# A change to a kernel

A Trainium2 kernel in Tile for eight cores. Each change is traced through the code before it is run; then its result is given, and at the end why.

## The inputs

From the reference program:

~~~python
D_MODEL = 1024
BATCH = 1
SEQ = 256
DEPTH = 1
PLE_DIM = 256
ATTN_HEADS = 8
HEAD_DIM = 64
ATTN_WIDTH = ATTN_HEADS * HEAD_DIM
MOBA_BLOCK = 256
MOBA_TOPK = 3
Q_CHUNK = 128
REL_BUCKETS = 32
REL_MAX_DIST = 128
SSM_WIDTH = 512
SSM_GROUP = 16
SSM_GROUPS = SSM_WIDTH // SSM_GROUP
SSM_STATE = 64
DT_MIN = 1e-3
DT_MAX = 1e-1
IN_SIZES = (ATTN_WIDTH, ATTN_WIDTH, ATTN_WIDTH, ATTN_WIDTH,
            SSM_WIDTH, SSM_WIDTH,
            D_MODEL, D_MODEL)
IN_WIDTH = sum(IN_SIZES)
IN_SPLITS = tuple(int(s) for s in np.cumsum(IN_SIZES)[:-1])
DEEPNORM_ALPHA = (2.0 * DEPTH) ** 0.25
DEEPNORM_BETA = (8.0 * DEPTH) ** -0.25
LN_EPS = 1e-5
kernel_name = "moba_s5_gated_hybrid_deepnorm"
_drawn_inputs = setup_float32
def setup_float32(seed: int = 0) -> dict:
    key = jax.random.key(0)
    ks = jax.random.split(key, 20)
    f32 = jnp.float32
    def nrm(k, shape, scale):
        return scale * jax.random.normal(k, shape, f32)
    n = jnp.arange(SSM_STATE, dtype=f32)
    return {
        'x': nrm(ks[0], (BATCH, SEQ, D_MODEL), 1.0),
        'p': nrm(ks[1], (DEPTH, BATCH, SEQ, PLE_DIM), 1.0),
        'w_in': nrm(ks[2], (DEPTH, D_MODEL, IN_WIDTH), D_MODEL ** -0.5),
        'w_attn_proj': nrm(ks[3], (DEPTH, ATTN_WIDTH, D_MODEL), ATTN_WIDTH ** -0.5),
        'w_ssm_proj': nrm(ks[4], (DEPTH, SSM_WIDTH, D_MODEL), SSM_WIDTH ** -0.5),
        'w_out': nrm(ks[5], (DEPTH, D_MODEL, D_MODEL), DEEPNORM_BETA * D_MODEL ** -0.5),
        'ssm_a_re': -0.5 * jnp.exp(nrm(ks[6], (DEPTH, SSM_GROUPS, SSM_STATE), 0.05)),
        'ssm_a_im': math.pi * n + nrm(ks[7], (DEPTH, SSM_GROUPS, SSM_STATE), 0.01),
        'ssm_log_dt': jax.random.uniform(ks[8], (DEPTH, SSM_GROUPS), f32,
                                         math.log(DT_MIN), math.log(DT_MAX)),
        'ssm_b_re': nrm(ks[9], (DEPTH, SSM_GROUPS, SSM_STATE, SSM_GROUP), (2 * SSM_GROUP) ** -0.5),
        'ssm_b_im': nrm(ks[10], (DEPTH, SSM_GROUPS, SSM_STATE, SSM_GROUP), (2 * SSM_GROUP) ** -0.5),
        'ssm_c_re': nrm(ks[11], (DEPTH, SSM_GROUPS, SSM_GROUP, SSM_STATE), SSM_STATE ** -0.5),
        'ssm_c_im': nrm(ks[12], (DEPTH, SSM_GROUPS, SSM_GROUP, SSM_STATE), SSM_STATE ** -0.5),
        'ssm_d': nrm(ks[13], (DEPTH, SSM_WIDTH), 1.0),
        'w_glu': nrm(ks[14], (DEPTH, SSM_WIDTH, 2 * SSM_WIDTH), SSM_WIDTH ** -0.5),
        'w_ple_gate': nrm(ks[15], (DEPTH, D_MODEL, D_MODEL), D_MODEL ** -0.5),
        'w_ple_proj': nrm(ks[16], (DEPTH, PLE_DIM, D_MODEL), PLE_DIM ** -0.5),
        'ln_g': 1.0 + nrm(ks[17], (DEPTH, D_MODEL), 0.02),
        'ln_b': nrm(ks[18], (DEPTH, D_MODEL), 0.02),
        'rel_bias': nrm(ks[19], (REL_BUCKETS, ATTN_HEADS), 0.5),
    }
def setup_float32(seed=0):
    import zlib
    import numpy as np
    out = dict(_drawn_inputs(seed))
    spreads = {}
    factors = {'ssm_a_re': 64.0,
     'ssm_a_im': 64.0,
     'ssm_log_dt': 64.0,
     'ssm_b_re': 64.0,
     'ssm_b_im': 64.0,
     'ssm_c_re': 64.0,
     'ssm_c_im': 64.0,
     'ln_g': 8.237,
     'ln_b': 8.331,
     'rel_bias': 4.79}
    for name, (base, spread) in spreads.items():
        noise = np.random.default_rng([zlib.crc32(name.encode()), seed]).standard_normal(out[name].shape)
        drawn = base * np.exp(spread * noise) if base else spread * noise
        out[name] = __import__('jax').numpy.asarray(drawn.astype(out[name].dtype))
    for name, factor in factors.items():
        out[name] = (out[name] * factor).astype(out[name].dtype)
    return out
def setup_inputs():
    return {k: jnp.asarray(v).astype(jnp.bfloat16) for k, v in setup_float32(0).items()}
~~~

## The kernel

This version passes the check below.

~~~python
import math
import numpy as np
import ml_dtypes
from concourse import mybir
import concourse.bass as bass
BF = mybir.dt.bfloat16
F32 = mybir.dt.float32
AF = mybir.ActivationFunctionType
OP = mybir.AluOpType
AX = mybir.AxisListType
PSUM = bass.MemoryType.PSUM
L = 8
NCH = 256 // L
NL = L + 1
NE = NL + 1
NI = NE + NCH
MAGIC = 12582912.0
NEG = -1.0e30
ALPHA = 2.0 ** 0.25
LN_EPS = 1e-5
GROUPS = [list(range(8))]
def input_shard_spec():
    r = ("core_a", "core_b", "hbm")
    return {
        "w_attn_proj": (None, None, r),
        "w_ssm_proj": (None, None, r),
        "w_out": (None, None, r),
        "w_ple_gate": (None, None, r),
        "w_ple_proj": (None, None, r),
        "ssm_a_re": (None, r, None),
        "ssm_a_im": (None, r, None),
        "ssm_log_dt": (None, r),
        "ssm_b_re": (None, r, None, None),
        "ssm_b_im": (None, r, None, None),
        "ssm_c_re": (None, r, None, None),
        "ssm_c_im": (None, r, None, None),
        "ssm_d": (None, r),
        "ln_g": (None, r),
        "ln_b": (None, r),
    }
def _bucket(d):
    if d < 16:
        return d
    return min(31, 16 + int(math.log(d / 16.0) / math.log(8.0) * 16))
def _onehot():
    oh = np.zeros((33, 512), np.float32)
    for e in range(2):
        for m in range(256):
            dist = 255 - e - 2 * m
            oh[_bucket(dist) if dist >= 0 else 32, 256 * e + m] = 1.0
    return oh.astype(ml_dtypes.bfloat16)
def kernel(tc, ins, outs):
    nc = tc.nc
    out = outs[0]
    oh_d = nc.inline_tensor(_onehot(), name="oh_d")
    with tc.sbuf_pool(name="sb", bufs=1) as sb, tc.tile_pool(name="pw", bufs=1, space=PSUM) as pwp, tc.tile_pool(
        name="ps", bufs=7, space=PSUM
    ) as pp, tc.manual_schedule():
        def T(shape, dt, name):
            return sb.tile(shape, dt, name=name)
        def P(name, dt=F32):
            return pp.tile([128, 512 if dt == F32 else 1024], dt, name=name, tag="ps")
        V, S, G, PE = nc.vector, nc.scalar, nc.gpsimd, nc.tensor
        dma = nc.sync.dma_start
        ld = T([128, 4], BF, "ld")
        ar = T([128, 2], BF, "ar")
        ai = T([128, 2], BF, "ai")
        xs = T([128, 2, 1024], BF, "xs")
        xv = ins["x"].rearrange("o (p e) n -> p (o e) n", e=2)
        s0 = ins["ssm_log_dt"][:, :]
        dma(out=ar[:], in_=ins["ssm_a_re"].rearrange("o (q h) p -> (o h p) q", h=2))
        dma(out=ld[:], in_=s0.to_broadcast([128, 4]))
        dma(out=xs[:, 0], in_=xv[:, 0])
        dma(out=xs[:, 1], in_=xv[:, 1])
        onehot = T([33, 512], BF, "onehot")
        bri = T([128, 2, 2, 16], BF, "bri")
        pid = nc.sync.partition_id()
        wv = ins["w_in"].rearrange("o (p k) (s n) -> p (o k) s n", p=128, n=512)
        wgv = ins["w_in"].rearrange("o (p k) n -> p (o k) n", p=128)
        wu = T([128, 8, 64], BF, "wu")
        dma(out=wu[:], in_=wv[:, :, 4, bass.ds(64 * pid, 64)])
        cri = T([64, 2, 64], BF, "cri")
        rb = T([33, 8], BF, "rb")
        dma(out=cri[:, 0], in_=ins["ssm_c_re"].rearrange("o g c p -> (o g c) p"))
        dma(out=cri[:, 1], in_=ins["ssm_c_im"].rearrange("o g c p -> (o g c) p"))
        warm = T([128, 512], BF, "warm")
        V.memset(warm[:], 0.0)
        ones = T([1, 128], BF, "ones")
        V.memset(ones[:], 1.0)
        pwarm = pwp.tile([128, 512], F32, name="pwarm")
        def heat(n, N=512):
            for _ in range(n):
                PE.matmul(pwarm[:, 0:N], warm[:, 0:128], warm[:, 0:N], start=True, stop=True)
        wsm = T([1, 2], F32, "wsm")
        def preload(f):
            S.activation(wsm[:, 0:1], warm[0:1, 0:1], f)
        preload(AF.Exp)
        pidv = nc.vector.partition_id()
        off2 = T([128, 2, NI], F32, "off2")
        V.memset(off2[:, 0], 0.25)
        V.memset(off2[:, 1], 0.0)
        epst = T([128, 1], F32, "epst")
        V.memset(epst[:], 4 * LN_EPS)
        ct = T([128, 2, 2, 32], F32, "ct")
        V.memset(ct[:], 0.0)
        kt = T([128, 4, 2, 2, 32], BF, "kt")
        V.memset(kt[:], 0.0)
        bmk = T([128, 2, 2, 32], BF, "bmk")
        V.memset(bmk[:], 0.0)
        z2 = T([128, 4, 224], BF, "z2")
        V.memset(z2[:], 0.0)
        rho = T([128, 2, 2, NCH], F32, "rho")
        V.memset(rho[:], 0.0)
        G.dma_start(out=ai[:], in_=ins["ssm_a_im"].rearrange("o (q h) p -> (o h p) q", h=2))
        idxs = T([128, 2, NI], F32, "idxs")
        G.iota(idxs[:, :, 0:NE], pattern=[[0, 2], [1, NE]], base=0, channel_multiplier=0, allow_small_or_imprecise_dtypes=True)
        G.iota(idxs[:, :, NE:], pattern=[[0, 2], [L, NCH]], base=L, channel_multiplier=0, allow_small_or_imprecise_dtypes=True)
        ident_t = T([128, 128], BF, "ident_t")
        G.memset(ident_t[:], 1.0)
        G.affine_select(out=ident_t[:], in_=ident_t[:], pattern=[[-1, 128]], compare_op=OP.is_equal, fill=0.0, base=0, channel_multiplier=1)
        ident = ident_t[:]
        G.dma_start(out=bri[:, 0], in_=ins["ssm_b_re"].rearrange("o (q h) p c -> (o h p) q c", h=2))
        G.dma_start(out=bri[:, 1], in_=ins["ssm_b_im"].rearrange("o (q h) p c -> (o h p) q c", h=2))
        G.memset(rb[32:33, :], NEG)
        G.dma_start(out=rb[0:32, :], in_=ins["rel_bias"][:, :])
        nid = T([128, 128], BF, "nid")
        G.tensor_scalar(out=nid[:], in0=ident, scalar1=-1.0, scalar2=None, op0=OP.mult)
        anti_t = T([128, 128], BF, "anti_t")
        G.memset(anti_t[:], 1.0)
        G.affine_select(out=anti_t[:], in_=anti_t[:], pattern=[[1, 128]], compare_op=OP.is_equal, fill=0.0, base=-127, channel_multiplier=1)
        anti = anti_t[:]
        G.tensor_copy(
            out=z2[:, :, 96:128].rearrange("p g (e c) -> p g e c", e=2),
            in_=ident.rearrange("p (e g c) -> p g e c", e=2, g=4),
        )
        def win(t, sec):
            dma(out=t, in_=wv[:, :, sec, bass.ds(64 * pid, 64)])
        wqk = T([128, 8, 2, 64], BF, "wqk")
        wz = T([128, 8, 2, 64], BF, "wz")
        wvv = T([128, 8, 64], BF, "wvv")
        wg = T([128, 2, 8, 128], BF, "wg")
        wglu = T([128, 4, 2, 64], BF, "wglu")
        wat = T([128, 4, 128], BF, "wat")
        wss = T([128, 4, 128], BF, "wss")
        wpg = T([128, 8, 128], BF, "wpg")
        dsk = T([64, 1], BF, "dsk")
        win(wqk[:, :, 0], 0)
        win(wqk[:, :, 1], 1)
        dma(out=dsk[:], in_=ins["ssm_d"].rearrange("o c -> c o"))
        dma(out=onehot[:], in_=oh_d[:, :])
        win(wvv[:], 2)
        win(wz[:, :, 1], 5)
        win(wz[:, :, 0], 3)
        for s in range(2):
            dma(
                out=wglu[:, :, s],
                in_=ins["w_glu"].rearrange("o (p k) (s n) -> p (o k) s n", p=128, s=2)[:, :, s, bass.ds(64 * pid, 64)],
            )
        tz = T([128, 384], BF, "tz")
        db = T([1, 512], BF, "db")
        lgl = T([1, 2, 128], BF, "lgl")
        og = T([64, 2, 128], BF, "og")
        ogg = [T([128, 4, 128], BF, f"ogg{h}") for h in range(2)]
        gy = T([128, 128], BF, "gy")
        gyg = [T([128, 4, 128], BF, f"gyg{h}") for h in range(2)]
        y2 = T([128, 2, 128], BF, "y2")
        y2g = [T([128, 4, 128], BF, f"y2g{h}") for h in range(2)]
        mx = T([128, 2, 128], BF, "mx")
        mxg = [T([128, 8, 128], BF, f"mxg{h}") for h in range(2)]
        st = [T([128, 6], F32, f"st{h}") for h in range(2)]
        stg = [T([128, 8, 6], F32, f"stg{h}") for h in range(2)]
        yo = [T([128, 128], BF, f"yo{h}") for h in range(2)]
        yog = [T([128, 8, 128], BF, f"yog{h}") for h in range(2)]
        with tc.collective(
            replica_groups=GROUPS,
            shared_outs=[t[:] for t in [*ogg, *gyg, *y2g, *mxg, *stg, *yog]],
            sems=12,
        ) as cc:
            nsem = [0]
            def exchange(dst, src, pat, **sizes):
                s = cc.sems[nsem[0]]
                nsem[0] += 1
                inc = cc.remote_dma_broadcast_einops(dst, src, remote_sem=s, repeat=pat, sizes=sizes or None)
                cc.wait_inc(s, inc, acquire=[dst])
            heat(6)
            dt = T([128, 2], F32, "dt")
            for h in range(2):
                S.activation(dt[64 * h : 64 * h + 64], ld[64 * h : 64 * h + 64, h::2], AF.Exp)
            lr = T([128, 2], F32, "lr")
            tt = T([128, 2], F32, "tt")
            mag = T([128, 2, NE], F32, "mag")
            tn = T([128, 2, 2, NI], F32, "tn")
            rn = T([128, 2, 2, NI], F32, "rn")
            fr_ = T([128, 2, 2, NI], F32, "fr_")
            trig = T([128, 2, 2, NI], F32, "trig")
            den = T([128, 2], F32, "den")
            den2 = T([128, 2], F32, "den2")
            den3 = T([128, 2], F32, "den3")
            rden = T([128, 2], F32, "rden")
            iv = T([128, 2, 2], F32, "iv")
            V.tensor_tensor(out=lr[:], in0=dt[:], in1=ar[:], op=OP.mult)
            V.scalar_tensor_tensor(out=tt[:], in0=dt[:], scalar=1.0 / (2 * math.pi), in1=ai[:], op0=OP.mult, op1=OP.mult)
            V.tensor_tensor(out=den[:], in0=ar[:], in1=ar[:], op=OP.mult)
            V.tensor_tensor(out=den2[:], in0=ai[:], in1=ai[:], op=OP.mult)
            for q in range(2):
                S.activation(mag[:, q], idxs[:, 0, 0:NE], AF.Exp, scale=lr[:, q : q + 1])
            preload(AF.Sin)
            V.scalar_tensor_tensor(out=tn[:, 0], in0=idxs[:], scalar=tt[:, 0:1], in1=off2[:], op0=OP.mult, op1=OP.add)
            V.scalar_tensor_tensor(out=tn[:, 1], in0=idxs[:], scalar=tt[:, 1:2], in1=off2[:], op0=OP.mult, op1=OP.add)
            rbh = T([33, 8], BF, "rbh")
            V.tensor_tensor(out=den3[:], in0=den[:], in1=den2[:], op=OP.add)
            V.tensor_scalar(out=rn[:], in0=tn[:], scalar1=MAGIC, scalar2=MAGIC, op0=OP.add, op1=OP.subtract)
            V.reciprocal(out=rden[:], in_=den3[:])
            V.tensor_tensor(out=fr_[:], in0=tn[:], in1=rn[:], op=OP.subtract)
            V.tensor_tensor(out=iv[:, 0], in0=ar[:], in1=rden[:], op=OP.mult)
            V.tensor_tensor(out=iv[:, 1], in0=ai[:], in1=rden[:], op=OP.mult)
            S.activation(trig[:], fr_[:], AF.Sin, scale=6.283185)
            G.tensor_copy(out=rho[:, :, :, 1:], in_=mag[:, :, L : L + 1].unsqueeze(1).to_broadcast([128, 2, 2, NCH - 1]))
            for h in range(2):
                G.tensor_copy(out=bmk[64 * h : 64 * h + 64, :, :, 16 * h : 16 * h + 16], in_=bri[64 * h : 64 * h + 64])
            xT = T([128, 8, 256], BF, "xT")
            heat(2, 128)
            pts = [[P(f"xt{a}{b}", BF) for b in range(2)] for a in range(2)]
            for a in range(2):
                for kk in range(8):
                    PE.transpose(pts[a][kk // 4][:, (kk % 4) * 128 : (kk % 4) * 128 + 128], xs[:, a, kk::8], ident)
            def xcopy(eng, a, b):
                o = xT[:, 4 * b : 4 * b + 4, 128 * a : 128 * a + 128]
                i_ = pts[a][b][:, 0:512].rearrange("p (k t) -> p k t", k=4)
                if eng is S:
                    S.copy(o, i_)
                else:
                    eng.tensor_copy(out=o, in_=i_)
            xcopy(V, 0, 0)
            xcopy(V, 0, 1)
            V.tensor_copy(out=rbh[:, 0:1], in_=rb[:, bass.ds(pidv, 1)])
            xcopy(S, 1, 0)
            spm = T([128, 2, 2, NCH], F32, "spm")
            S.copy(spm[:, 0], trig[:, :, 1, NE:])
            S.activation(spm[:, 1], trig[:, :, 1, NE:], AF.Copy, scale=-1.0)
            E = T([128, 2, 2, NE], F32, "E")
            V.tensor_tensor(out=E[:], in0=trig[:, :, :, 0:NE], in1=mag[:].unsqueeze(2).to_broadcast([128, 2, 2, NE]), op=OP.mult)
            wp = T([128, 4, 2, L, 16], BF, "wp")
            def wprod(eng, n):
                b_, e_ = ((0, 0), (1, 1), (1, 0), (0, 1))[n]
                eng.tensor_tensor(
                    out=wp[:, n],
                    in0=bri[:, b_].unsqueeze(2).to_broadcast([128, 2, L, 16]),
                    in1=E[:, :, e_, 0:L].unsqueeze(3).to_broadcast([128, 2, L, 16]),
                    op=OP.mult,
                )
            wprod(V, 0)
            xcopy(V, 1, 1)
            for n in range(1, 4):
                wprod(V, n)
            dl = T([128, 2, 2, NL], F32, "dl")
            g1 = T([128, 2, 2, NL], F32, "g1")
            g2 = T([128, 2, 2, NL], F32, "g2")
            ep = T([128, 3, 2, NL], F32, "ep")
            G.tensor_tensor(out=dl[:], in0=E[:, :, :, 1:], in1=E[:, :, :, 0:NL], op=OP.subtract)
            G.tensor_tensor(out=g1[:], in0=dl[:], in1=iv[:, 0].unsqueeze(2).unsqueeze(3).to_broadcast([128, 2, 2, NL]), op=OP.mult)
            G.tensor_tensor(out=g2[:], in0=dl[:], in1=iv[:, 1].unsqueeze(2).unsqueeze(3).to_broadcast([128, 2, 2, NL]), op=OP.mult)
            G.tensor_tensor(out=ep[:, 0], in0=g1[:, :, 0], in1=g2[:, :, 1], op=OP.add)
            G.tensor_tensor(out=ep[:, 1], in0=g1[:, :, 1], in1=g2[:, :, 0], op=OP.subtract)
            G.tensor_tensor(out=ep[:, 2], in0=g2[:, :, 0], in1=g1[:, :, 1], op=OP.subtract)
            pb = P("pb")
            PE.matmul(pb[0:1, 0:512], rbh[:, 0:1], onehot[:], start=True, stop=True)
            u2 = T([128, 128], BF, "u2")
            pu = P("pu")
            for e in range(2):
                for k in range(8):
                    PE.matmul(
                        pu[64 - 64 * e : 128 - 64 * e, 0:128],
                        wu[:, k],
                        xT[:, k, e * 128 : e * 128 + 128],
                        start=(k == 0),
                        stop=(k == 7),
                        tile_position=(0, 64 - 64 * e),
                    )
            S.copy(u2[:], pu[:, 0:128])
            pc = P("pc")
            for ri in range(2):
                for e in range(2):
                    PE.matmul(
                        pc[64 * e : 64 * e + 64, ri * 64 : ri * 64 + 64],
                        cri[:, ri],
                        ident[0:64, 0:64],
                        start=True,
                        stop=True,
                        tile_position=(0, 64 * e),
                    )
            pw = [P("pw0"), P("pw1")]
            def w1t(ri):
                for q in range(2):
                    o = pw[ri][:, q * 128 : q * 128 + 128]
                    PE.matmul(o, wp[:, 2 * ri, q].rearrange("p l c -> p (l c)"), ident, start=True, stop=False)
                    PE.matmul(o, wp[:, 2 * ri + 1, q].rearrange("p l c -> p (l c)"), nid[:] if ri == 0 else ident, start=False, stop=True)
            w1t(0)
            p8 = P("p8")
            for g in range(4):
                for l in range(0, L, 2):
                    PE.matmul(
                        p8[:, g * NCH : g * NCH + NCH],
                        z2[:, g, 96 - 16 * l : 224 - 16 * l],
                        u2[:, 3 - l // 2 :: 4],
                        start=(l == 0),
                        stop=(l == L - 2),
                    )
            w1t(1)
            w1 = T([128, 2, 2, 128], BF, "w1")
            u8 = T([128, 4, NCH], BF, "u8")
            pcv = pc[:, 0:128].rearrange("p (r q h c) -> p r q h c", r=2, q=2, h=2)
            for h in range(2):
                S.copy(ct[64 * h : 64 * h + 64, 0, :, 16 * h : 16 * h + 16], pcv[64 * h : 64 * h + 64, 0, :, h])
                S.activation(ct[64 * h : 64 * h + 64, 1, :, 16 * h : 16 * h + 16], pcv[64 * h : 64 * h + 64, 1, :, h], AF.Copy, scale=-1.0)
            S.copy(w1[:, 0].rearrange("p q s -> p (q s)"), pw[0][:, 0:256])
            S.copy(u8[:].rearrange("p g k -> p (g k)"), p8[:, 0:128])
            S.copy(w1[:, 1].rearrange("p q s -> p (q s)"), pw[1][:, 0:256])
            S.copy(db[:], pb[0:1, 0:512])
            preload(AF.Gelu)
            sdb = db[0:1, 0:1]
            dma(out=tz[:], in_=bass.AP(sdb.tensor, sdb.offset, [sdb.ap[0], (1, 128), (1, 384)]))
            dma(out=wg[:, 1], in_=wgv[:, :, bass.ds(4096 + 128 * pid, 128)])
            dma(out=wss[:], in_=ins["w_ssm_proj"].rearrange("o (p k) n -> p (o k) n", p=128))
            pqk = P("pqk")
            def qk(ks):
                for k in ks:
                    PE.matmul(pqk[:, 0:256], wqk[:, k].rearrange("p s n -> p (s n)"), xT[:, k], start=(k == 0), stop=(k == 7))
            pS = P("pS")
            for ri in range(2):
                for q in range(2):
                    for h in range(2):
                        PE.matmul(
                            pS[64 * h : 64 * h + 64, (ri * 2 + q) * NCH : (ri * 2 + q + 1) * NCH],
                            w1[:, ri, q, 64 * h : 64 * h + 64],
                            u8[:, 2 * q + h],
                            start=True,
                            stop=True,
                            tile_position=(0, 64 * h),
                        )
            qk(range(8))
            qT = T([64, 256], BF, "qT")
            kT = T([64, 256], BF, "kT")
            ca = T([128, 4, NL, 2, 32], BF, "ca")
            def cprod(eng, n):
                c_, e_ = ((0, 0), (1, 1), (0, 2), (1, 0))[n]
                eng.tensor_tensor(
                    out=ca[:, n],
                    in0=ct[:, c_].unsqueeze(1).to_broadcast([128, NL, 2, 32]),
                    in1=ep[:, e_].rearrange("p q l -> p l q").unsqueeze(3).to_broadcast([128, NL, 2, 32]),
                    op=OP.mult,
                )
            cprod(V, 0)
            cprod(G, 1)
            cprod(G, 3)
            cprod(V, 2)
            dd = T([64, 64], BF, "dd")
            G.tensor_tensor(out=dd[:], in0=ident[0:64, 0:64], in1=dsk[:].to_broadcast([64, 64]), op=OP.mult)
            cosb = trig[:, :, 0, NE:].unsqueeze(1).to_broadcast([128, 2, 2, NCH])
            pSv = pS[:, 0:128].rearrange("p (r q k) -> p r q k", r=2, q=2)
            r1 = T([128, 2, 2, NCH], F32, "r1")
            r2 = T([128, 2, 2, NCH], F32, "r2")
            sr = T([128, 2, 2, NCH], F32, "sr")
            gg = T([128, 2, 2, NCH], F32, "gg")
            V.tensor_tensor(out=r1[:], in0=pSv, in1=cosb, op=OP.mult)
            V.tensor_tensor(out=r2[:], in0=pSv[:, ::-1], in1=spm[:], op=OP.mult)
            V.tensor_tensor(out=sr[:], in0=r1[:], in1=r2[:], op=OP.add)
            V.tensor_tensor_scan(
                out=gg[:].rearrange("p r q k -> p (r q k)"),
                data0=rho[:].rearrange("p r q k -> p (r q k)"),
                data1=sr[:].rearrange("p r q k -> p (r q k)"),
                initial=0.0,
                op0=OP.mult,
                op1=OP.add,
            )
            h1 = T([128, 2, 2, NCH], F32, "h1")
            h2 = T([128, 2, 2, NCH], F32, "h2")
            hh = T([128, 2, 2, NCH], BF, "hh")
            V.tensor_tensor(out=h1[:], in0=gg[:], in1=cosb, op=OP.mult)
            V.tensor_tensor(out=h2[:], in0=gg[:, ::-1], in1=spm[:], op=OP.mult)
            V.tensor_tensor(out=hh[:], in0=h1[:], in1=h2[:], op=OP.subtract)
            pz = P("pz")
            def zz(ks):
                for k in ks:
                    PE.matmul(pz[:, 0:256], wz[:, k].rearrange("p s n -> p (s n)"), xT[:, k], start=(k == 0), stop=(k == 7))
            S.activation(qT[:], pqk[0:64, 0:256], AF.Copy, scale=0.125)
            S.copy(kT[:], pqk[64:128, 0:256])
            wpp = T([128, 2, 128], BF, "wpp")
            pin = T([128, 2, 256], BF, "pin")
            pv = P("pv")
            for a in range(2):
                for k in range(8):
                    PE.matmul(pv[:, a * 64 : a * 64 + 64], xT[:, k, a * 128 : a * 128 + 128], wvv[:, k], start=(k == 0), stop=(k == 7))
            pk = [P("pk0"), P("pk1")]
            for n in range(4):
                for m in range(2):
                    for q in range(2):
                        r0 = 64 * m + 32 * q
                        PE.matmul(
                            pk[m][r0 : r0 + 32, 32 * (1 - m) : 256].rearrange("p (l c) -> p l c", c=32),
                            bmk[:, n // 2, q],
                            ca[:, n, 0 : 7 + m, q],
                            start=(n == 0),
                            stop=False,
                            tile_position=(0, r0),
                            skip_group_check=True,
                        )
            for m in range(2):
                for q in range(2):
                    r0 = 64 * m + 32 * q
                    PE.matmul(
                        pk[m][r0 : r0 + 32, 32 * (1 - m) : 32 * (2 - m)],
                        ident[0:64, 32 * q : 32 * q + 32],
                        dd[:, 32 * q : 32 * q + 32],
                        start=False,
                        stop=True,
                        tile_position=(0, r0),
                        skip_group_check=True,
                    )
            ktv = kt[:].rearrange("p s e q c -> p (s e) q c")
            for m in range(2):
                for q in range(2):
                    r0 = 64 * m + 32 * q
                    o = ktv[r0 : r0 + 32, 1 - m :, q]
                    i_ = pk[m][r0 : r0 + 32, 32 * (1 - m) : 256].rearrange("p (l c) -> p l c", c=32)
                    if m == 1:
                        S.copy(o, i_)
                    else:
                        V.tensor_copy(out=o, in_=i_)
            vs = T([128, 2, 64], BF, "vs")
            V.tensor_copy(out=vs[:].rearrange("p a d -> p (a d)"), in_=pv[:, 0:128])
            py = P("py")
            yv = py[:, 0:128].rearrange("c (k i) -> c k i", i=4)
            PE.matmul(py[:, 0:128], warm[:, 0:128], warm[:, 0:128], start=True, stop=False, skip_group_check=True)
            for n in (0, 1, 3, 2):
                for i in range(4):
                    for e in range(2):
                        for q in range(2):
                            r0 = 64 * e + 32 * q
                            PE.matmul(
                                yv[r0 : r0 + 32, 1:, i],
                                ca[:, n, 2 * i + e + 1, q],
                                hh[:, n // 2, q, 0 : NCH - 1],
                                start=False,
                                stop=False,
                                tile_position=(0, r0),
                                skip_group_check=True,
                            )
            uv = u2[:].rearrange("c (k i) -> c k i", i=4)
            for s in range(4):
                PE.matmul(
                    yv[:, :, s:],
                    kt[:, s].rearrange("p e q c -> p (e q c)"),
                    uv[:, :, 0 : 4 - s],
                    start=False,
                    stop=(s == 3),
                    skip_group_check=True,
                )
            pl = P("pl")
            for e in range(2):
                PE.matmul(pl[:, 256 * e : 256 * e + 256], qT[:, 128 * e : 128 * e + 128], kT[:], start=True, stop=False, skip_group_check=True)
                for f in range(2):
                    o = (256, 1, 0, 256)[2 * e + f]
                    PE.matmul(
                        pl[:, 256 * e + 128 * f : 256 * e + 128 * f + 128], anti, tz[:, o : o + 128], start=False, stop=(f == 1), skip_group_check=True
                    )
            zz(range(8))
            thz = T([128, 256], F32, "thz")
            S.activation(gy[:], py[:, 0:128], AF.Gelu)
            for e in range(2):
                exchange(gyg[e][:], gy[64 * e : 64 * e + 64, :], "R (p k) t -> S (R p) k t", k=4)
            preload(AF.Exp)
            G.memset(wg[0:1, 0, 0, 0:1], 0.0)
            dma(out=wg[:, 0], in_=wgv[:, :, bass.ds(3072 + 128 * pid, 128)])
            dma(out=wat[:], in_=ins["w_attn_proj"].rearrange("o (p k) n -> p (o k) n", p=128))
            dma(out=pin[:], in_=ins["p"].rearrange("o b (q e) n -> q (o b e) n", e=2))
            dma(out=wpp[:], in_=ins["w_ple_proj"].rearrange("o (p k) n -> p (o k) n", p=128))
            pgl = [P("pgl0"), P("pgl1")]
            for h in range(2):
                for s in (1, 0):
                    for k in range(4):
                        PE.matmul(
                            pgl[h][64:128, s * 128 : s * 128 + 128], wglu[:, k, s], gyg[h][:, k], start=(k == 0), stop=(k == 3), tile_position=(0, 64)
                        )
            sz = T([128, 256], F32, "sz")
            nm = T([128, 2], F32, "nm")
            V.reduce_max(out=nm[:], in_=pl[:].rearrange("p (e j) -> p e j", e=2), axis=AX.X, negate=True)
            sm = T([128, 2], F32, "sm")
            rs = [T([128, 1], F32, f"rs{e}") for e in range(2)]
            ex = [T([128, 256], BF, f"ex{e}") for e in range(2)]
            pr = [T([128, 256], BF, f"pr{e}") for e in range(2)]
            prT = [T([128, 256], BF, f"prT{e}") for e in range(2)]
            tb = T([128, 2, 128], F32, "tb")
            az = T([128, 2, 128], F32, "az")
            def expo(e):
                S.activation(ex[e][:], pl[:, 256 * e : 256 * e + 256], AF.Exp, bias=nm[:, e : e + 1], accum_out=sm[:, e : e + 1])
            def prob(e):
                V.reciprocal(out=rs[e][:], in_=sm[:, e : e + 1])
                V.tensor_scalar(out=pr[e][:], in0=ex[e][:], scalar1=rs[e][:], scalar2=0.5, op0=OP.mult, op1=OP.mult)
            def y2half(e):
                V.tensor_tensor(out=az[64:128, e], in0=pgl[e][64:128, 0:128], in1=sz[64:128, 128 * e : 128 * e + 128], op=OP.mult)
                V.scalar_tensor_tensor(out=y2[64:128, e], in0=tb[64:128, e], scalar=1.0, in1=az[64:128, e], op0=OP.add, op1=OP.mult)
                exchange(y2g[e][:], y2[64:128, e], "R (p k) t -> S (R p) k t", k=4)
            expo(0)
            S.activation(thz[:], pz[:, 0:256], AF.Tanh, scale=0.5)
            S.activation(tb[64:128, 0], pgl[0][64:128, 128:256], AF.Tanh, scale=0.5)
            expo(1)
            S.activation(tb[64:128, 1], pgl[1][64:128, 128:256], AF.Tanh, scale=0.5)
            prob(0)
            V.scalar_tensor_tensor(out=sz[:], in0=thz[:], scalar=1.0, in1=pz[:, 0:256], op0=OP.add, op1=OP.mult)
            y2half(0)
            prob(1)
            y2half(1)
            ppt = [P("ppt0", BF), P("ppt1", BF)]
            po = [P("po0"), P("po1")]
            pgs = P("pgs")
            for e in range(2):
                for i in range(2):
                    PE.transpose(ppt[e][:, i * 128 : i * 128 + 128], pr[e][:, i * 128 : i * 128 + 128], ident)
                S.copy(prT[e][:], ppt[e][:, 0:256])
                for k in range(4 * e, 4 * e + 4):
                    PE.matmul(pgs[:, 0:256], wg[:, 1, k], xT[:, k], start=(k == 0), stop=(k == 7))
                for i in range(2):
                    PE.matmul(po[e][0:64, 0:128], vs[:, i], prT[e][:, 128 * i : 128 * i + 128], start=(i == 0), stop=(i == 1))
                V.tensor_tensor(out=og[:, e], in0=po[e][0:64, 0:128], in1=sz[0:64, 128 * e : 128 * e + 128], op=OP.mult)
                exchange(ogg[e][:], og[:, e], "R (p k) t -> S (R p) k t", k=4)
            wo = T([128, 8, 128], BF, "wo")
            G.memset(wpg[0:1, 0, 0:1], 0.0)
            dma(out=wpg[:], in_=ins["w_ple_gate"].rearrange("o (p k) n -> p (o k) n", p=128))
            dma(out=wo[:], in_=ins["w_out"].rearrange("o (p k) n -> p (o k) n", p=128))
            dma(out=lgl[:, 0], in_=ins["ln_g"][0:1, :])
            dma(out=lgl[:, 1], in_=ins["ln_b"][0:1, :])
            pga = P("pga")
            for k in range(8):
                PE.matmul(pga[:, 0:256], wg[:, 0, k], xT[:, k], start=(k == 0), stop=(k == 7))
            tgh = T([128, 256], F32, "tgh")
            S.activation(tgh[:], pgs[:, 0:256], AF.Tanh, scale=0.5)
            tgs = T([128, 256], F32, "tgs")
            G.tensor_scalar(out=tgs[:], in0=tgh[:], scalar1=0.25, scalar2=0.25, op0=OP.mult, op1=OP.add)
            tga = T([128, 256], F32, "tga")
            S.activation(tga[:], pga[:, 0:256], AF.Tanh, scale=0.5)
            mya = T([128, 2, 128], F32, "mya")
            mys = T([128, 2, 128], F32, "mys")
            pys = [P("pys0"), P("pys1")]
            pya = [P("pya0"), P("pya1")]
            for h in range(2):
                for k in range(4):
                    PE.matmul(pys[h][:, 0:128], wss[:, k], y2g[h][:, k], start=(k == 0), stop=(k == 3))
                V.tensor_tensor(out=mys[:, h], in0=pys[h][:, 0:128], in1=tgs[:, 128 * h : 128 * h + 128], op=OP.mult)
            for h in range(2):
                for k in range(4):
                    PE.matmul(pya[h][:, 0:128], wat[:, k], ogg[h][:, k], start=(k == 0), stop=(k == 3))
                V.scalar_tensor_tensor(
                    out=mya[:, h], in0=tga[:, 128 * h : 128 * h + 128], scalar=1.0, in1=pya[h][:, 0:128], op0=OP.add, op1=OP.mult
                )
                V.tensor_tensor(out=mx[:, h], in0=mys[:, h], in1=mya[:, h], op=OP.add)
                exchange(mxg[h][:], mx[:, h], "R (p k) t -> S (R p) k t", k=8)
            pT = T([128, 2, 256], BF, "pT")
            ppx = P("ppx", BF)
            for k in range(2):
                for a in range(2):
                    PE.transpose(ppx[:, k * 256 + a * 128 : k * 256 + a * 128 + 128], pin[:, a, k::2], ident)
            S.copy(pT[:].rearrange("p k t -> p (k t)"), ppx[:, 0:512])
            ppj = [P("ppj0"), P("ppj1")]
            ppg = [P("ppg0"), P("ppg1")]
            tp = T([128, 2, 128], F32, "tp")
            pe2 = T([128, 2, 128], F32, "pe2")
            base = T([128, 2, 128], F32, "base")
            for e in range(2):
                for k in range(2):
                    PE.matmul(ppj[e][:, 0:128], pT[:, k, 128 * e : 128 * e + 128], wpp[:, k], start=(k == 0), stop=(k == 1))
            for e in range(2):
                for k in range(8):
                    PE.matmul(ppg[e][:, 0:128], xT[:, k, 128 * e : 128 * e + 128], wpg[:, k], start=(k == 0), stop=(k == 7))
                S.activation(tp[:, e], ppg[e][:, 0:128], AF.Tanh, scale=0.5)
                V.scalar_tensor_tensor(out=pe2[:, e], in0=tp[:, e], scalar=1.0, in1=ppj[e][:, 0:128], op0=OP.add, op1=OP.mult)
                V.scalar_tensor_tensor(
                    out=base[:, e], in0=xs[:, e, bass.ds(128 * pidv, 128)], scalar=2.0 * ALPHA, in1=pe2[:, e], op0=OP.mult, op1=OP.add
                )
            plg = P("plg")
            lgb = T([128, 2, 128], F32, "lgb")
            PE.matmul(plg[:, 0:256], ones[0:1, :], lgl[:].rearrange("o s n -> o (s n)"), start=True, stop=True)
            S.copy(lgb[:].rearrange("p s n -> p (s n)"), plg[:, 0:256])
            preload(AF.Sqrt)
            pre = T([128, 2, 128], F32, "pre")
            for h in range(2):
                pmo = P(f"pmo{h}")
                for k in range(8):
                    PE.matmul(pmo[:, 0:128], mxg[h][:, k], wo[:, k], start=(k == 0), stop=(k == 7))
                V.tensor_tensor(out=pre[:, h], in0=pmo[:, 0:128], in1=base[:, h], op=OP.add)
                V.bn_stats(out=st[h][:], in_=pre[:, h])
                exchange(stg[h][:], st[h][:], "R p f -> S p R f")
            mv = T([128, 2, 2], F32, "mv")
            sd = T([128, 2], F32, "sd")
            rstd = T([128, 2], F32, "rstd")
            nrm = T([128, 2, 128], F32, "nrm")
            ov = out.rearrange("o (p e) n -> p (o e) n", e=2)
            for h in range(2):
                V.bn_aggr(out=mv[:, h], in_=stg[h][:].rearrange("p r f -> p (r f)"))
                S.activation(sd[:, h : h + 1], mv[:, h, 1:2], AF.Sqrt, bias=epst[:])
                V.scalar_tensor_tensor(out=nrm[:, h], in0=pre[:, h], scalar=mv[:, h, 0:1], in1=lgb[:, 0], op0=OP.subtract, op1=OP.mult)
                V.reciprocal(out=rstd[:, h : h + 1], in_=sd[:, h : h + 1])
                V.scalar_tensor_tensor(out=yo[h][:], in0=nrm[:, h], scalar=rstd[:, h : h + 1], in1=lgb[:, 1], op0=OP.mult, op1=OP.add)
                exchange(yog[h][:], yo[h][:], "R p n -> S p R n")
                dma(out=ov[:, h], in_=yog[h][:].rearrange("p r n -> p (r n)"))
~~~

## The check

Each version is built for the chip and then run in the instruction-level simulator with its race detector on. The run must end, and the outputs must be finite and agree with the reference within bounds. A version can fail by a data race, a semaphore race, a deadlock, NaN or inf, wrong values, a read of memory that it has not written, or a refusal by the build. The simulator fills memory that was never written with NaN and refuses most reads of bytes that still belong to an earlier tile. Tile gives a tile its slot at its first write; tiles of one tag take their slots in the order in which the code first writes them, while other ready work may be reordered; a deadlock over slots is found when the kernel is built.

## Change 1, to the kernel above

~~~diff
--- before.py
+++ after.py
@@ -3,6 +3,7 @@
 import ml_dtypes
 from concourse import mybir
 import concourse.bass as bass
+from concourse.replica_groups import get_cc_xor_peer_info
 BF = mybir.dt.bfloat16
 F32 = mybir.dt.float32
 AF = mybir.ActivationFunctionType
@@ -81,8 +82,6 @@
         dma(out=wu[:], in_=wv[:, :, 4, bass.ds(64 * pid, 64)])
         cri = T([64, 2, 64], BF, "cri")
         rb = T([33, 8], BF, "rb")
-        dma(out=cri[:, 0], in_=ins["ssm_c_re"].rearrange("o g c p -> (o g c) p"))
-        dma(out=cri[:, 1], in_=ins["ssm_c_im"].rearrange("o g c p -> (o g c) p"))
         warm = T([128, 512], BF, "warm")
         V.memset(warm[:], 0.0)
         ones = T([1, 128], BF, "ones")
@@ -145,10 +144,12 @@
         wpg = T([128, 8, 128], BF, "wpg")
         dsk = T([64, 1], BF, "dsk")
         win(wqk[:, :, 0], 0)
+        dma(out=cri[:, 0], in_=ins["ssm_c_re"].rearrange("o g c p -> (o g c) p"))
+        dma(out=cri[:, 1], in_=ins["ssm_c_im"].rearrange("o g c p -> (o g c) p"))
         win(wqk[:, :, 1], 1)
-        dma(out=dsk[:], in_=ins["ssm_d"].rearrange("o c -> c o"))
         dma(out=onehot[:], in_=oh_d[:, :])
         win(wvv[:], 2)
+        dma(out=dsk[:], in_=ins["ssm_d"].rearrange("o c -> c o"))
         win(wz[:, :, 1], 5)
         win(wz[:, :, 0], 3)
         for s in range(2):
@@ -182,6 +183,23 @@
                 nsem[0] += 1
                 inc = cc.remote_dma_broadcast_einops(dst, src, remote_sem=s, repeat=pat, sizes=sizes or None)
                 cc.wait_inc(s, inc, acquire=[dst])
+            def gather(dst, src):
+                s = cc.sems[nsem[0]]
+                nsem[0] += 1
+                for arm in tc.SwitchCoreId([mybir.EngineType.Pool], n=128):
+                    r = arm.logical % 8
+                    to = get_cc_xor_peer_info(arm.logical, r)
+                    cc.remote_dma(
+                        dst[:, r],
+                        src[:],
+                        remote_sem=s,
+                        pid=to.peer_pid,
+                        routing_id=to.peer_routing_id,
+                        dma_engine_mask=to.peer_dma_mask,
+                    )
+                    if r == 0:
+                        n = sum(get_cc_xor_peer_info(arm.logical, x).peer_dma_mask.bit_count() for x in range(8))
+                        cc.wait_inc(s, n, acquire=[dst[:]])
             heat(6)
             dt = T([128, 2], F32, "dt")
             for h in range(2):
@@ -233,7 +251,6 @@
                     eng.tensor_copy(out=o, in_=i_)
             xcopy(V, 0, 0)
             xcopy(V, 0, 1)
-            V.tensor_copy(out=rbh[:, 0:1], in_=rb[:, bass.ds(pidv, 1)])
             xcopy(S, 1, 0)
             spm = T([128, 2, 2, NCH], F32, "spm")
             S.copy(spm[:, 0], trig[:, :, 1, NE:])
@@ -253,6 +270,7 @@
             xcopy(V, 1, 1)
             for n in range(1, 4):
                 wprod(V, n)
+            V.tensor_copy(out=rbh[:, 0:1], in_=rb[:, bass.ds(pidv, 1)])
             dl = T([128, 2, 2, NL], F32, "dl")
             g1 = T([128, 2, 2, NL], F32, "g1")
             g2 = T([128, 2, 2, NL], F32, "g2")
@@ -263,8 +281,6 @@
             G.tensor_tensor(out=ep[:, 0], in0=g1[:, :, 0], in1=g2[:, :, 1], op=OP.add)
             G.tensor_tensor(out=ep[:, 1], in0=g1[:, :, 1], in1=g2[:, :, 0], op=OP.subtract)
             G.tensor_tensor(out=ep[:, 2], in0=g2[:, :, 0], in1=g1[:, :, 1], op=OP.subtract)
-            pb = P("pb")
-            PE.matmul(pb[0:1, 0:512], rbh[:, 0:1], onehot[:], start=True, stop=True)
             u2 = T([128, 128], BF, "u2")
             pu = P("pu")
             for e in range(2):
@@ -307,6 +323,8 @@
                         stop=(l == L - 2),
                     )
             w1t(1)
+            pb = P("pb")
+            PE.matmul(pb[0:1, 0:512], rbh[:, 0:1], onehot[:], start=True, stop=True)
             w1 = T([128, 2, 2, 128], BF, "w1")
             u8 = T([128, 4, NCH], BF, "u8")
             pcv = pc[:, 0:128].rearrange("p (r q h c) -> p r q h c", r=2, q=2, h=2)
@@ -601,5 +619,5 @@
                 V.scalar_tensor_tensor(out=nrm[:, h], in0=pre[:, h], scalar=mv[:, h, 0:1], in1=lgb[:, 0], op0=OP.subtract, op1=OP.mult)
                 V.reciprocal(out=rstd[:, h : h + 1], in_=sd[:, h : h + 1])
                 V.scalar_tensor_tensor(out=yo[h][:], in0=nrm[:, h], scalar=rstd[:, h : h + 1], in1=lgb[:, 1], op0=OP.mult, op1=OP.add)
-                exchange(yog[h][:], yo[h][:], "R p n -> S p R n")
+                gather(yog[h], yo[h])
                 dma(out=ov[:, h], in_=yog[h][:].rearrange("p r n -> p (r n)"))
~~~

### Trace

1. The hunks in order.
 - Import of `get_cc_xor_peer_info`.
 - The two `cri` loads leave the place after `wu` and go behind `win(wqk[:, :, 0], 0)` on the sync queue.
 - The `dsk` load moves behind `win(wvv[:], 2)`.
 - New `gather(dst, src)`: one collective semaphore per call, `tc.SwitchCoreId` over Pool with 128 arms, one `remote_dma` per arm, and a `wait_inc` only in arms with `r == 0`.
 - The `rbh` copy on V moves behind the `wprod` calls.
 - `pb` and its matmul move behind `w1t(1)` (tag "ps", 7 slots).
 - The last loop calls `gather(yog[h], yo[h])` in place of `exchange`. The store from `yog[h]` is unchanged.

2. `cri`. It is written by two sync DMAs, now after `wu` and `wqk[:, :, 0]`. It is read by `PE.matmul(pc[...], cri[:, ri], ident[0:64, 0:64], ...)`. Could a load wait on something that needs `pc`? The destination is a fresh bufs=1 tile and the source is an input. The neighbouring loads, `win(...)` before and after, also have fresh destinations. No wait can come back to PE. The matmul's data dependency on `cri` stays, because the writes precede the read in the code. Closed.

3. `dsk`. The first read is `G.tensor_tensor(out=dd[:], ..., in1=dsk[:].to_broadcast([64, 64]))`, far below the moved load. The queue between its old and its new place holds only `onehot` and the `win` load of `wvv`. Both halves of `cri` and all 64 rows of `dsk` are still written once under the same name. Closed.

4. `rbh`. The writer is now `V.tensor_copy(out=rbh[:, 0:1], in_=rb[:, bass.ds(pidv, 1)])`, after `wprod(V, 3)`. The reader is `PE.matmul(pb[0:1, 0:512], rbh[:, 0:1], onehot[:], ...)`. `rb` is written by a Pool memset of row 32 and a DMA of rows 0 to 31, both earlier.
 Does V now wait on PE work that needs `rbh`? Its predecessors are `xcopy(V, 1, 1)`, which needs the transposes, and the `wprod` calls, which need `bri` and `E`. `E` comes from `trig` and `mag`. None depends on `pb`, so there is no cycle.

5. PSUM slots of tag "ps". First writes are now xt00, xt01, xt10, xt11 (1 to 4), `pu` 5, `pc` 6, `pw0` 7, `p8` 8, `pw1` 9, `pb` 10, `pS` 11, `pqk` 12.
 With 7 slots, numbers 8 to 11 need the four transpose tiles back. These are released by three V copies and one S copy, `xcopy(S, 1, 0)`, all before any consumer of those later tiles. Number 12 needs one more release: `pu`, by `S.copy(u2[:], pu[:, 0:128])`.
 Could S stand in front of that copy waiting for `pb`? The S order is `u2`, the `ct` copies from `pc`, `w1[:, 0]`, `u8`, `w1[:, 1]`, then `S.copy(db[:], pb[0:1, 0:512])`. PE issues `pb` before `pS`, and `pb` needs a transpose slot, V's copy and the `onehot` load. The S chain therefore moves.
 From `pS` on, the order of first writes is as before, and `pb` is read no later than before relative to `tz`. No slot cycle is found.

6. `pb` write and read. The matmul writes row 0, 512 fp32 columns: 2048 bytes, one bank, with `start=True, stop=True`. K is 33 on both operands. The Trainium skill limits one matmul output to one bank, and that is met. `db` is still complete before the `tz` DMA. Closed.

7. Semaphore numbers. The calls are gy 2, y2 2, og 2, mx 2, st 2 and yo 2: 12 in all, against `sems=12`. The two `gather` calls take `cc.sems[10]` and `cc.sems[11]`. `nsem[0]` is raised once per call, outside the arm loop, so all 128 arms use the same semaphore. No index overflow, and no sharing between `h = 0` and `h = 1`.

8. `gather`, run by core. `r = arm.logical % 8` and `to = get_cc_xor_peer_info(arm.logical, r)`. By its name the helper gives the peer `logical ^ r`; its body is not printed.
 - Logical 0: r = 0, peer 0 ^ 0 = 0. It sends `yo` to `yog[:, 0]` of core 0 and waits.
 - Logical 3: r = 3, peer 3 ^ 3 = 0. It sends to `yog[:, 3]` of core 0.
 - Logical 7: peer 0, slot 7.
 - Logical 11: r = 3, peer 11 ^ 3 = 8, the first core of the next group.
 Each arm holds exactly one `remote_dma`; no loop over x sends to the others. The root receives eight slices of `[128, 128]` bf16, and no other core receives any.

9. Does the root's count fit? `n` sums `peer_dma_mask.bit_count()` over x = 0..7 as seen from core 0. The arriving increments come from masks that sender x computed for its pair with core 0. If the mask width is symmetric within a pair, the sums agree. The helper's body and the increment per engine are not printed, so this cannot be settled further. Since `n` is a full total of single-purpose increments, no partial set can meet it. The Trainium skill says that only a DMA's full count means that its data landed, and a wait for the sum respects that.

10. The store: `dma(out=ov[:, h], in_=yog[h][:].rearrange("p r n -> p (r n)"))`. It stands outside the switch, so every core issues it. On core 0 it follows `cc.wait_inc(s, n, acquire=[dst[:]])`, and all eight slots are written.
 On core 3, who writes `yog[h]`? The tile is created by `yog = [T([128, 8, 128], BF, f"yog{h}") ...]` with no memset. Core 3's own `remote_dma` writes to core 0, since its peer is 0. Its own slot 3 is not filled locally either. Formerly `exchange(yog[h][:], yo[h][:], "R p n -> S p R n")` broadcast to all cores and waited everywhere.
 So under the XOR reading of step 8, cores 1 to 7 read 128 x 1024 bf16 elements per half that no instruction ever wrote.

11. Does something make those reads harmless? They would be, if only the root's output were examined and an unwritten read raised nothing. The deliberate `if r == 0` suggests a design in which only the root's `out` counts. The printed text limits neither the check nor the store to core 0: the outputs must be finite, and a read of unwritten memory is itself listed as a failure. The store has no guard by core. The suspicion stands, with the examined core as the one open point.

12. Ordering of the remaining accesses. `yo[h]` is written by V before the Pool arm reads `src[:]`. `yog[0]` and `yog[1]` are distinct, and each is written once by peers, in disjoint slots `[:, r]`. Two senders never share a slot, so no data race is seen at the root. On cores 1 to 7 nothing waits on and nothing increments `cc.sems[10]` or `cc.sems[11]`, so no hang follows there.

13. Weighing. The moved loads, `rbh` and `pb` close on slots and data order. The single fault is the root-only gather followed by a store on all cores. It holds on every schedule: seven cores read `yog0` and `yog1` unwritten, and what reaches their `out` is the NaN fill. The first event is the read of unwritten memory; the NaN output follows from it. Forecast: failure by an unwritten read, with a pass likely only if the other cores' output and their reads are not examined.

Verdict before the run: it reads memory that it has not written, or goes out of bounds (chance of passing: 42 in 100).

### Result

The version read memory that it had not written, or went out of bounds.

~~~text
concourse.bass_interp.WorkerFailure: Worker process crashed during simulation: 2 (exit code 1), 3 (exit code 1), 4 (exit code 1), 5 (exit code 1), 6 (exit code 1), 7 (exit code 1), 8 (exit code 1)
Worker 2 raised RuntimeError: Attempt to read data for sbuf tensor yog0_203 (id: 59) accessed memory that's uninitialized
(The other workers' errors are in this exception's `raised`, and on stderr.)
~~~

## Trying a fix

Step 10 found this fault. `yog0_203` is `yog[0]`; workers 2 to 8 are likely cores 1 to 7, worker 1 the root. The unguarded store needs the same `r == 0` arm as its wait; it must issue from Pool, the switch's only engine. `h = 1` needs it too.

~~~diff
--- before.py
+++ after.py
@@ -184,5 +184,5 @@
                 inc = cc.remote_dma_broadcast_einops(dst, src, remote_sem=s, repeat=pat, sizes=sizes or None)
                 cc.wait_inc(s, inc, acquire=[dst])
-            def gather(dst, src):
+            def gather(dst, src, res):
                 s = cc.sems[nsem[0]]
                 nsem[0] += 1
@@ -201,4 +201,5 @@
                         n = sum(get_cc_xor_peer_info(arm.logical, x).peer_dma_mask.bit_count() for x in range(8))
                         cc.wait_inc(s, n, acquire=[dst[:]])
+                        G.dma_start(out=res, in_=dst[:].rearrange("p r n -> p (r n)"))
             heat(6)
             dt = T([128, 2], F32, "dt")
@@ -620,4 +621,3 @@
                 V.reciprocal(out=rstd[:, h : h + 1], in_=sd[:, h : h + 1])
                 V.scalar_tensor_tensor(out=yo[h][:], in0=nrm[:, h], scalar=rstd[:, h : h + 1], in1=lgb[:, 1], op0=OP.mult, op1=OP.add)
-                gather(yog[h], yo[h])
-                dma(out=ov[:, h], in_=yog[h][:].rearrange("p r n -> p (r n)"))
+                gather(yog[h], yo[h], ov[:, h])
~~~

Only cores that receive all eight slices now read `yog[h]`, and the read inside the arm waits for that arm's `n`. Pool on core 0 may wait there before its second send, but the peers' first sends need nothing from that send, so no cycle. The main risk is that `out` of cores 1 to 7 stays unwritten and may be examined. The peer masks may also give another count than `n`. The root-only design speaks for a pass. Chance of passing: 68 in 100.

The patched version passed the check.

The pass confirms that storing only in the `r == 0` arms ends the unwritten reads and that the check accepts `out` left unwritten on cores 1 to 7. It does not confirm behaviour on a chip, where the patched version was not run. It cures both halves, giving up the store's place on the sync queue. "must issue from Pool" is too strong: `SwitchCoreId` takes a list of engines, which could be widened.

## Why change 1 failed

The rule that decides the case is in the check's description: a store's read of an SBUF tile that was never written fails, on whichever core it runs. Before the change, `exchange` filled `yog[h]` on every core and each core's store waited for it, so the store needed no guard.

On a chip (not run), the failing version would store leftover bytes on those seven cores, while core 0 would store the gathered result. Only the checker objects, so long as core 0's output is the one used.

The trace in hindsight. Step 10 decided it: no memset, a root-only push and an unguarded store.

Step 12 is false in "On cores 1 to 7 nothing waits on and nothing increments". In the failing version the store after the join waits for the largest count over the arms, and the join pads the other arms up to it. Those cores do have a count and a wait, and the padding meets it. The conclusion that no hang follows stands, and the first run reached the read.

Steps 8 and 9 rested on the unprinted helper body. The seven failed workers bear out the single root, and the patched version's pass supports the count there.

Step 11's open doubt is settled by the patched version: it writes no `out` on cores 1 to 7 and passes, so their outputs do not count, though their reads are checked.

Step 13 is false in "what reaches their `out` is the NaN fill" and in the NaN output that it lets follow. The simulator refused the read itself, so that store delivered no NaN.

The recount holds: 12 semaphores, pool tiles 8 to 12, eight slots.

To carry over. When an all-core broadcast becomes a gather to one root, check every later read of the destination that still runs on the other cores, and ask who writes those bytes there, even if only the root's output counts.
